# A change to a kernel

A Trainium2 kernel in Tile for eight cores. Each change is traced through the code before it is run; then its result is given, and at the end why.

## The inputs

From the reference program:

~~~python
D_MODEL = 1024
BATCH = 1
SEQ = 256
DEPTH = 1
DEC_BATCH = 1
DEC_SEQ = 2048
PAST_LEN = 512
GRID_W = 64
N_HEADS = 4
HEAD_DIM = 64
V_DIM = 2 * HEAD_DIM
ATTN_WIDTH = N_HEADS * V_DIM
QK_WIDTH = N_HEADS * 2 * HEAD_DIM
N_FOUR_GROUPS = 4
FOUR_GROUP = 128
FOUR_WIDTH = N_FOUR_GROUPS * FOUR_GROUP
PROJ_WIDTH = 2 * QK_WIDTH + ATTN_WIDTH + FOUR_WIDTH
MIX_WIDTH = ATTN_WIDTH + FOUR_WIDTH
D_FF = 4 * D_MODEL
ROPE_BASE = 10000.0
ROPE_AXIS_DIM = HEAD_DIM // 2
Q_BLOCK = 128
EPS = 1e-6
kernel_name = "hybrid_diffattn_fnet_prefix_dit_step"
_drawn_inputs = setup_float32
def setup_float32(seed: int = 0) -> dict:
    key = jax.random.key(0)
    ks = jax.random.split(key, 24)
    f32 = jnp.float32
    nrm = lambda k, shape, s: (jax.random.normal(k, shape, f32) * s)
    return {
        'x_prompt': nrm(ks[0], (BATCH, SEQ, D_MODEL), 1.0),
        'x_sample': nrm(ks[1], (DEC_BATCH, DEC_SEQ, D_MODEL), 1.0),
        'c': nrm(ks[2], (DEC_BATCH, D_MODEL), 1.0),
        'cache_k': nrm(ks[3], (DEC_BATCH, DEPTH, PAST_LEN, N_HEADS, 2, HEAD_DIM), 1.0),
        'cache_v': nrm(ks[4], (DEC_BATCH, DEPTH, PAST_LEN, N_HEADS, V_DIM), 1.0),
        'c_ctx': nrm(ks[5], (D_MODEL,), 1.0),
        'w_mod': nrm(ks[6], (DEPTH, D_MODEL, 6 * D_MODEL), 0.5 * D_MODEL ** -0.5),
        'b_mod': nrm(ks[7], (DEPTH, 6 * D_MODEL), 0.02),
        'norm1_g': 1.0 + nrm(ks[8], (DEPTH, D_MODEL), 0.02),
        'w_in': nrm(ks[9], (DEPTH, D_MODEL, PROJ_WIDTH), D_MODEL ** -0.5),
        'q_norm_g': 1.0 + nrm(ks[10], (DEPTH, HEAD_DIM), 0.02),
        'k_norm_g': 1.0 + nrm(ks[11], (DEPTH, HEAD_DIM), 0.02),
        'lambda_q1': nrm(ks[12], (DEPTH, HEAD_DIM), 0.1),
        'lambda_k1': nrm(ks[13], (DEPTH, HEAD_DIM), 0.1),
        'lambda_q2': nrm(ks[14], (DEPTH, HEAD_DIM), 0.1),
        'lambda_k2': nrm(ks[15], (DEPTH, HEAD_DIM), 0.1),
        'subln_g': 1.0 + nrm(ks[16], (DEPTH, V_DIM), 0.02),
        'w_four': nrm(ks[17], (DEPTH, N_FOUR_GROUPS, FOUR_GROUP, FOUR_GROUP), FOUR_GROUP ** -0.5),
        'w_out': nrm(ks[18], (DEPTH, MIX_WIDTH, D_MODEL), MIX_WIDTH ** -0.5),
        'norm2_g': 1.0 + nrm(ks[19], (DEPTH, D_MODEL), 0.02),
        'w1': nrm(ks[20], (DEPTH, D_MODEL, D_FF), D_MODEL ** -0.5),
        'w2': nrm(ks[21], (DEPTH, D_FF, D_MODEL), D_FF ** -0.5),
    }
def setup_float32(seed=0):
    import zlib
    import numpy as np
    out = dict(_drawn_inputs(seed))
    spreads = {}
    factors = {'cache_k': 4.783,
     'cache_v': 4.024,
     'norm1_g': 3.117,
     'q_norm_g': 8.0,
     'k_norm_g': 2.759,
     'lambda_q1': 8.0,
     'lambda_k1': 3.667,
     'lambda_q2': 64.0,
     'lambda_k2': 8.0,
     'subln_g': 23.943,
     'norm2_g': 6.17}
    for name, (base, spread) in spreads.items():
        noise = np.random.default_rng([zlib.crc32(name.encode()), seed]).standard_normal(out[name].shape)
        drawn = base * np.exp(spread * noise) if base else spread * noise
        out[name] = __import__('jax').numpy.asarray(drawn.astype(out[name].dtype))
    for name, factor in factors.items():
        out[name] = (out[name] * factor).astype(out[name].dtype)
    return out
def setup_inputs():
    return {k: jnp.asarray(v).astype(jnp.bfloat16) for k, v in setup_float32(0).items()}
~~~

## The kernel

This version passes the check below. Parts that the changes do not touch are left out, as marked.

~~~python
import math
import numpy as np
import ml_dtypes
from concourse import mybir
import concourse.bass as bass
from concourse.masks import make_identity
BF = mybir.dt.bfloat16
F32 = mybir.dt.float32
HF = mybir.dt.float16
ACTF = mybir.ActivationFunctionType
OP = mybir.AluOpType
AX = mybir.AxisListType
G8 = [list(range(8))]
EPS = 1e-6
LAM_INIT = 0.8 - 0.6 * math.exp(-0.3 * 0)
def input_shard_spec():
    hd = ("core_a", "core_b")
# ... lines 18 to 26 left out
def _tables():
# ... lines 28 to 32 left out
        for par in range(2):
# ... lines 34 to 45 left out
    dft = np.zeros((2, 128, 2, 2, 4, 2, 256), np.float64)
    cc = np.arange(4)
# ... lines 48 to 56 left out
    dftp = np.zeros((2, 128, 2, 2, 128), np.float64)
# ... lines 58 to 65 left out
    dch = np.stack([np.cos(ang), np.sin(ang)], 1) / math.sqrt(128)
# ... lines 67 to 70 left out
def kernel(tc, ins, outs):
# ... lines 72 to 74 left out
    pid = nc.partition_id()
    head = pid // 2
    half = pid % 2
# ... lines 78 to 80 left out
    dft_d = nc.inline_tensor(dft_np, name="dft_tab")
    dftp_d = nc.inline_tensor(dftp_np, name="dftp_tab")
    dch_d = nc.inline_tensor(dch_np, name="dch_tab")
    import contextlib
    with contextlib.ExitStack() as st:
        P = st.enter_context(tc.sbuf_pool(name="cst", bufs=1))
        W = st.enter_context(tc.sbuf_pool(name="wk", bufs=2))
        PS = st.enter_context(tc.psum_pool(name="ps", bufs=2))
        PA = st.enter_context(tc.psum_pool(name="pa", bufs=1))
        R1 = st.enter_context(tc.sbuf_pool(name="r1", bufs=1))
        R2 = st.enter_context(tc.sbuf_pool(name="r2", bufs=1))
        R3 = st.enter_context(tc.sbuf_pool(name="r3", bufs=1))
        KB = 1024
        place = {
            "win": (R1, 0), "wm": (R1, 32 * KB), "xt": (R1, 44 * KB), "xp": (R1, 48 * KB), "xo": (R1, 52 * KB),
            "xpT": (R1, 54 * KB), "hT": (R1, 58 * KB), "hpT": (R1, 62 * KB), "snd_kq": (R1, 66 * KB),
            "snd_v": (R1, 72 * KB), "snd_f": (R1, 76 * KB),
            "wo": (R1, 64 * KB), "hid": (R1, 64 * KB), "rx_yp": (R1, 16 * KB), "ysp": (R1, 32 * KB),
            "dft": (R2, 0), "rx_kq": (R2, 16 * KB), "rx_v": (R2, 22 * KB), "rx_f": (R2, 26 * KB),
            "Ke0": (R2, 30 * KB), "Ke1": (R2, 35 * KB), "VE": (R2, 47 * KB),
            "Qe0": (R2, 42 * KB), "Qe1": (R2, 44 * KB), "feo": (R2, 52 * KB + 512), "eo0": (R2, 56 * KB + 512),
            "eo1": (R2, 58 * KB + 512), "rx_kv": (R2, 60 * KB + 512),
            "mixT": (R3, 0), "h2": (R3, 0), "snd_a": (R3, 4608), "rx_a": (R3, 4608 + 2048),
            "snd_c": (R3, 4608 + 4096), "rx_c": (R3, 4608 + 4096 + 2560), "x2T": (R3, 4608),
        }
        for j_ in range(8):
            place[f"w1_{j_}"] = (R1, 8 * KB * j_)
            place[f"w2_{j_}"] = (R2, 8 * KB * j_)
        def T(shape, dt=BF, name=None):
            if name in place:
                pl, off = place[name]
# ... lines 112 to 120 stand in the diff
        ones = T([128, 128], BF, "ones")
        v.memset(ones[:], 1.0)
        epsT = T([128, 1], F32, "epsT")
        v.memset(epsT[:], EPS)
        ident16 = T([128, 128], HF, "ident16")
        v.tensor_copy(ident16[:], ident[:])
        def rsqrt(out_ap, in_ap, inv_n):
            ln = W.tile([128, 288], F32, name="ln", tag="ln")
            n = in_ap.free_size()
            s.activation(ln[:, 0:n], in_ap, ACTF.Ln, scale=inv_n, bias=epsT[:])
# ... lines 131 to 136 stand in the diff
        dma2(out=vr[0:8, :], in_=ins["c"][0].rearrange("(k p) -> k p", p=128))
# ... lines 138 to 149 stand in the diff
            dma(out=wm[:, 2 * j:2 * j + 2, :], in_=wmd[:, 2 * j:2 * j + 2, :])
        win = T([128, 8, 2048], BF, "win")
        wind = ins["w_in"][0].rearrange("(k p) n -> p k n", p=128)
# ... lines 153 to 191 stand in the diff
            v.memset(bones[m * 64:(m + 1) * 64, m * 64:(m + 1) * 64], 1.0)
        ptv = PS.tile([128, 1024], BF, name="tp", tag="tp", bufs=2)
        t.transpose(ptv[:, 0:35], vr[:, :], ident[0:35, 0:35])
        vt = T([128, 35], F32, "vt")
        v.tensor_copy(vt[:], ptv[:, 0:35])
        ev = T([128, 16], F32, "ev")
        s.activation(ev[:], vt[:, 0:16], ACTF.Exp, scale=-1.0)
        v.tensor_scalar(ev[:], ev[:], 1.0, None, op0=OP.add)
        v.reciprocal(ev[:], ev[:])
# ... lines 201 to 244 stand in the diff
            pt = PS.tile([128, 1024], BF, name="tp", tag="tp", bufs=2)
            ptv_ = pt[:, 0:8 * np_].rearrange("p (k n) -> p k n", k=8)
            for k in range(8):
                t.transpose(ptv_[:, k, :], src[:, k * 128:(k + 1) * 128], ident[0:np_, 0:np_])
            return ptv_, dst
        for j in range(2):
            a, d = transpose_rows(xt[:, j, :], 128, xT[:, :, j * 128:(j + 1) * 128])
            (v.tensor_copy if j else s.copy)(d, a)
        def rstd_b(sq, n, name):
            pst = PS.tile([128, 512], F32, name="mm", tag="mm", bufs=2)
            for k in range(8):
                t.matmul(pst[:, 0:n], lhsT=ones[:], rhs=sq[:, k, 0:n], start=(k == 0), stop=(k == 7))
            rb = W.tile([128, 288], BF, name="rb", tag="rb")
            rsqrt(rb[:, 0:n], pst[:, 0:n], 1.0 / 1024)
            return rb
        hT = T([128, 8, 256], HF, "hT")
        hpT = T([128, 8, 256], HF, "hpT")
        def norm_rows(src, dst, c):
            sq = tmp([128, 8, 288], BF, "sq")
            v.tensor_tensor(sq[:, :, 0:256], src[:, :, 0:256], src[:, :, 0:256], op=OP.mult)
# ... lines 265 to 274 stand in the diff
        rx_v = T([128, 8, 256], BF, "rx_v")
        snd_f = T([128, 8, 256], BF, "snd_f")
        rx_f = T([128, 8, 256], BF, "rx_f")
        def rms_heads(ps_ap, ng, out_ap):
            sq_ = tmp([128, 8, 64], F32, "sqp")
            s.activation(sq_[:, 0:ng, :], ps_ap, ACTF.Square)
            ss = W.tile([128, 8], F32, name="ssh", tag="ssh")
            v.reduce_sum(ss[:, 0:ng], sq_[:, 0:ng, :], axis=AX.X)
            rs = W.tile([128, 8], F32, name="rsh", tag="rsh")
            rsqrt(rs[:, 0:ng], ss[:, 0:ng], 1.0 / 64)
            v.tensor_tensor(out_ap, ps_ap, rs[:, 0:ng].unsqueeze(2).to_broadcast([128, ng, 64]), op=OP.mult)
        kqv = snd_kq[:].rearrange("p (h x) f -> p h x f", x=2)
        for sec in (1, 0):
            pk_ = PS.tile([128, 2, 2, 256], F32, name="sT", tag="sT", bufs=2)
            for hp in range(2):
                for h in range(2):
                    c0 = sec * 512 + (2 * hp + h) * 128
                    for k in range(8):
                        t.matmul(pk_[:, hp, h, :], lhsT=win[:, k, c0:c0 + 128], rhs=hT[:, k, :],
                                 start=(k == 0), stop=(k == 7))
                pp = pk_[:, hp].rearrange("p h n -> p (h n)")
                sqh = tmp([128, 512], F32, "sqh")
                s.activation(sqh[:], pp, ACTF.Square)
                ssb = PS.tile([128, 512], F32, name="mm", tag="mm", bufs=2)
                t.matmul(ssb[:], lhsT=bones[:], rhs=sqh[:], start=True, stop=True)
                lnh = tmp([128, 512], F32, "lnh")
                s.activation(lnh[:], ssb[:], ACTF.Ln, scale=1.0 / 64, bias=epsT[:])
                rst = tmp([128, 512], F32, "rst")
                s.activation(rst[:], lnh[:], ACTF.Exp, scale=-0.5)
                kn = tmp([128, 512], HF, "kn")
                v.scalar_tensor_tensor(kn[:], pp, gcol[:, sec:sec + 1], rst[:], op0=OP.mult, op1=OP.mult)
                pr = PS.tile([128, 512], F32, name="tpr", tag="tp", bufs=2)
                t.matmul(pr[:], lhsT=rot[:], rhs=kn[:], start=True, stop=True)
                t1 = tmp([128, 512], HF, "t1")
                t2 = tmp([128, 512], HF, "t2")
                def h2(ap):
                    return ap.rearrange("p (h n) -> p h n", h=2)
                def tab(j):
                    return rope[:, j:j + 1, :].to_broadcast([128, 2, 256])
                v.tensor_tensor(h2(t1[:]), h2(kn[:]), tab(0), op=OP.mult)
                v.tensor_tensor(h2(t2[:]), h2(pr[:]), tab(1), op=OP.mult)
                if sec == 1:
                    v.tensor_tensor(kqv[:, 2 * hp:2 * hp + 2, 0, 0:256], h2(t1[:]), h2(t2[:]), op=OP.add)
                    s.copy(kqv[:, 2 * hp:2 * hp + 2, 1, 0:256], kqv[:, 2 * hp:2 * hp + 2, 0, 0:256])
                else:
# ... lines 320 to 331 stand in the diff
                for k in range(8):
                    t.matmul(pp[:], lhsT=hT[:, k, par * 128:(par + 1) * 128],
                             rhs=win[:, k, sec * 512:(sec + 1) * 512], start=(k == 0), stop=(k == 7))
# ... lines 335 to 388 stand in the diff
            t.transpose(pt[:, j * 128:(j + 1) * 128], ck[:, j, :], ident[:])
        v.tensor_copy(KTc[:], pt[:, 0:512])
        snd_a = T([128, 8, 128], BF, "snd_a")
        rx_a = T([128, 8, 128], BF, "rx_a")
        snd_c = T([128, 8, 160], BF, "snd_c")
        rx_c = T([128, 8, 160], BF, "rx_c")
        mb = T([128, 2, 64], HF, "mb")
        v.memset(mb[:], 0.0)
        def max_units(qsel, nqt, chunks, mxc):
            def unit(qt, j):
                ch = chunks[j]
                w = ch[0].free_size()
                sp = PS.tile([128, 2, 2, 256], F32, name="sT", tag="sT", bufs=2)
                sp = sp[:].rearrange("p a b c -> p a (b c)")
                for m in range(2):
                    t.matmul(sp[:, m, 0:w], lhsT=qsel(qt, m), rhs=ch[m],
                             start=True, stop=True)
                v.reduce_max(mxc[:, qt, :, j], sp[:, :, 0:w], axis=AX.X)
            return [(lambda a=qt, b=j: unit(a, b)) for qt in range(nqt) for j in range(len(chunks))]
        def put_max(mxc, nqt, nch, Q0, Q1):
            mm_ = W.tile([128, 2, 2], F32, name="mmx", tag="mmx")
            v.reduce_max(mm_[:, 0:nqt, :], mxc[:, 0:nqt, :, 0:nch], axis=AX.X)
            v.tensor_scalar(mb[:, 0:nqt, :].rearrange("p q (a b) -> p q a b", a=2)[:, :, :, 0], mm_[:, 0:nqt, :], -1.0, None, op0=OP.mult)
            tpm = PS.tile([128, 1024], HF, name="tp", tag="tp", bufs=2)
            for qt in range(nqt):
                t.transpose(tpm[0:64, qt * 128:(qt + 1) * 128], mb[:, qt, :], ident16[:])
            v.tensor_copy(Q0, tpm[0:1, 0:nqt * 128])
            v.tensor_copy(Q1, tpm[32:33, 0:nqt * 128])
        def soft_block(Qe, q0, nqt, Ke, Vx, nkt, dests, extra, stat=None):
            wq = nqt * 128
            acc = [PS.tile([128, 512], F32, name="mm", tag="mm", bufs=2) for _ in range(nqt)]
            pend = None
            def av(pt_, k0):
                for i in range(2):
                    kt = k0 + i
                    for m in range(2):
                        for qt in range(nqt):
                            t.matmul(acc[qt][:, m * 129:(m + 1) * 129], lhsT=pt_[:, i, m, qt * 128:(qt + 1) * 128],
                                     rhs=Vx[:, kt, 0:129], start=(kt == 0 and m == 0), stop=(kt == nkt - 1),
                                     skip_group_check=True)
# ... lines 429 to 442 left out
            for qt in range(nqt):
                ac = acc[qt]
# ... lines 445 to 447 left out
                if stat is not None:
                    v.tensor_scalar(stat[:, qt, 0:2], zz, 1e36, None, op0=OP.is_le)
                v.tensor_tensor(rz[:, 1:2], rz[:, 1:2], nlam[:], op=OP.mult)
                to = W.tile([128, 128], F32, name="to", tag="to")
                v.tensor_scalar(to[:], ac[:, 129:257], rz[:, 1:2], None, op0=OP.mult)
                oo = W.tile([128, 128], F32, name="oo", tag="oo")
                v.scalar_tensor_tensor(oo[:], ac[:, 0:128], rz[:, 0:1], to[:], op0=OP.mult, op1=OP.add)
                sqo = W.tile([128, 128], F32, name="sqo", tag="sqo")
                sso = W.tile([128, 1], F32, name="sso", tag="sso")
                s.activation(sqo[:], oo[:], ACTF.Square, accum_out=sso[:])
                if stat is not None:
                    v.tensor_scalar(stat[:, qt, 2:3], sso[:], 3e38, None, op0=OP.is_le)
                rso = W.tile([128, 1], F32, name="rso", tag="rso")
                rsqrt(rso[:], sso[:], 1.0 / 128)
                on = W.tile([128, 128], BF, name="on", tag="on")
                v.tensor_scalar(on[:], oo[:], rso[:], None, op0=OP.mult)
                po = PS.tile([128, 1024], BF, name="tp", tag="tp", bufs=2)
                t.transpose(po[:, 0:128], on[:], ident[:])
                d, shp = dests[qt]
                src = po[:, 0:128]
# ... lines 468 to 473 stand in the diff
            v.tensor_copy(Qpe[m][0:64, :], QTp[m * 64:(m + 1) * 64, :])
            v.tensor_copy(Kpe[m][0:64, :], KTp[m * 64:(m + 1) * 64].rearrange("p a b -> p (a b)"))
            g.memset(Kpe[m][64:65, :], 1.0)
        mxp = T([128, 2, 2, 5], F32, "mxp")
        for u in max_units(lambda qt, m: QTp[m * 64:(m + 1) * 64, :], 1, [[KTp[m * 64:(m + 1) * 64].rearrange("p a b -> p (a b)") for m in range(2)]], mxp):
            u()
        put_max(mxp, 1, 1, Qpe[0][64:65, :], Qpe[1][64:65, :])
        soft_block([q[:] for q in Qpe], 0, 1, [k[:] for k in Kpe], VEp, 2, [(snd_c[:, :, 128:144], 8)], [])
        pg = PS.tile([128, 512], F32, name="mm", tag="mm", bufs=2)
        for j in range(2):
            t.matmul(pg[:, j * 128:(j + 1) * 128], lhsT=dch[:, j, :], rhs=wf[:], start=True, stop=True)
        gm = T([128, 4, 128], BF, "gm")
        for j in range(4):
            v.tensor_scalar(gm[:, j, :], pg[:, (j // 2) * 128:(j // 2 + 1) * 128], 1.0 if j % 2 == 0 else -1.0, None, op0=OP.mult)
        pf = PS.tile([128, 512], F32, name="mm", tag="mm", bufs=2)
        for j in range(2):
            t.matmul(pf[:, 0:256], lhsT=fpr[:, j, :], rhs=dftp[:, j, :], start=(j == 0), stop=(j == 1))
        uvp = T([128, 256], BF, "uvp")
        v.tensor_copy(uvp[:], pf[:, 0:256])
        pf2 = PS.tile([128, 512], F32, name="mm", tag="mm", bufs=2)
# ... lines 494 to 496 left out
        feo = T([128, 2, 4, 2, 128], BF, "feo")
        rfv = rx_f[:].rearrange("p r (a e) -> p r a e", a=2)
        v.tensor_tensor(feo[:, 0], rfv[:, 0:4], rfv[:, 4:8], op=OP.add)
        v.tensor_tensor(feo[:, 1], rfv[:, 0:4], rfv[:, 4:8], op=OP.subtract)
        for p in range(2):
            eo = T([128, 2, 2, 256], BF, f"eo{p}")
            for e in range(2):
                pe = PS.tile([128, 512], F32, name="mm", tag="mm", bufs=2)
                for c in range(4):
                    t.matmul(pe[:], lhsT=feo[:, p, c, e, :], rhs=dft[:, p, e, c, :], start=(c == 0), stop=(c == 3))
                (v.tensor_copy if e else s.copy)(eo[:, e].rearrange("p a b -> p (a b)"), pe[:])
            py = PS.tile([128, 512], F32, name="mm", tag="mm", bufs=2)
            for lh in range(2):
                oc, os_ = (0, 3) if lh == 0 else (1, 2)
                o = py[:, lh * 256:(lh + 1) * 256]
                t.matmul(o, lhsT=gm[:, 0, :], rhs=eo[:, 0, 0, :], start=True, stop=False)
                t.matmul(o, lhsT=gm[:, 3, :], rhs=eo[:, 0, 1, :], start=False, stop=False)
# ... lines 514 to 562 stand in the diff
        v.tensor_copy(okb[:], okr[:])
        pk = PS.tile([128, 512], F32, name="mm", tag="mm", bufs=2)
        t.matmul(pk[0:1, 0:1], lhsT=okb[:], rhs=ones[:, 0:1], start=True, stop=True)
        oki = T([1, 1], mybir.dt.int32, "oki")
# ... lines 567 to 573 stand in the diff
            cc.wait_inc(r0, 16, acquire=[rx_a[:]])
        mixT = T([128, 8, 288], BF, "mixT")
        v.tensor_copy(mixT[:, 0:4, 0:256], rx_a[:].rearrange("p (h x) i -> p h (x i)", x=2))
        rcv = rx_c[:].rearrange("p (h x) f -> p h x f", x=2)
        for par in range(2):
            v.tensor_copy(mixT[:, 4:8, par * 128:(par + 1) * 128].rearrange("p h (x i) -> p h x i", x=2),
                          rcv[:, :, :, par * 64:(par + 1) * 64])
        for j in range(2):
# ... lines 582 to 588 stand in the diff
                t.matmul(pp[:, 0:288], lhsT=wo[:, k, dm * 128:(dm + 1) * 128], rhs=mixT[:, k, :], start=(k == 0), stop=(k == 7))
            for (a0, a1, c) in ((0, 256, 0), (256, 288, 1)):
                v.scalar_tensor_tensor(x2T[:, dm, a0:a1], pp[:, a0:a1], modv[:, 16 + dm, c:c + 1], xT[:, dm, a0:a1],
                                       op0=OP.mult, op1=OP.add)
            s.activation(sq2[:, dm, :], x2T[:, dm, :], ACTF.Square)
        rb = rstd_b(sq2, 288, "r2")
        h2 = T([128, 8, 288], BF, "h2")
        for dm in range(8):
            hn = W.tile([128, 288], BF, name="hn2", tag="hn2")
            v.tensor_tensor(hn[:], x2T[:, dm, :], rb[:], op=OP.mult)
            for (a0, a1, c) in ((0, 256, 0), (256, 288, 1)):
                v.tensor_scalar(h2[:, dm, a0:a1], hn[:, a0:a1], A2[:, dm, c:c + 1], modv[:, 24 + dm, c:c + 1],
                                op0=OP.mult, op1=OP.add)
        W2 = [T([128, 4, 1024], BF, f"w2_{j}") for j in range(8)]
        for j in range(8):
            v.tensor_copy(W2[j][0:1, 0, 0:1], mixT[0:1, 0, 0:1])
            dma(out=W2[j][:], in_=ins["w2"][0].rearrange("(k p) n -> p k n", p=128)[:, 4 * j:4 * j + 4, :])
        hid = T([128, 32, 288], BF, "hid")
        for f in range(32):
            pp = PS.tile([128, 512], F32, name="mm", tag="mm", bufs=2)
            for k in range(8):
                t.matmul(pp[:, 0:288], lhsT=W1[f // 4][:, k, (f % 4) * 128:(f % 4 + 1) * 128], rhs=h2[:, k, :],
                         start=(k == 0), stop=(k == 7))
            rl = W.tile([128, 288], F32, name="rl", tag="rl")
            s.activation(rl[:], pp[:, 0:288], ACTF.Relu)
# ... lines 614 to 617 left out
        for q in range(4):
            ys = W.tile([128, 2, 256], BF, name="ys", tag="ys")
            ry = R1.tile([128, 8, 512], BF, name="ry", tag="ry", offset=0, bufs=2)
            for d2 in range(2):
                dm = 2 * q + d2
                pp = PS.tile([128, 512], F32, name="mm", tag="mm", bufs=2)
# ... lines 624 to 630 left out
                po = PS.tile([128, 1024], BF, name="tp", tag="tp", bufs=2)
# ... lines 632 to 636 left out
            with tc.collective(replica_groups=G8, shared_outs=[ry[:]], sems=1) as cc:
                (r0,) = cc.sems
                cc.remote_dma_broadcast_einops(ry[:], ys[:].rearrange("p a n -> p (a n)"), remote_sem=r0, repeat="R p f -> S p R f")
                cc.wait_inc(r0, 16, acquire=[ry[:]])
# ... lines 641 to 643 left out
        with tc.collective(replica_groups=G8, shared_outs=[rx_yp[:]], sems=1) as cc:
            (r0,) = cc.sems
            cc.remote_dma_broadcast_einops(rx_yp[:], ysp[:], remote_sem=r0, repeat="R p f -> S p R f")
            cc.wait_inc(r0, 16, acquire=[rx_yp[:]])
        o0 = outs[0][0].rearrange("(h o i) d -> h i o d", h=2, o=8)
        for hh in range(2):
            dma(out=o0[hh], in_=rx_yp[16 * hh:16 * hh + 16, :, :])
~~~

## The check

Each version is built for the chip and then run in the instruction-level simulator with its race detector on. The run must end, and the outputs must be finite and agree with the reference within bounds. A version can fail by a data race, a semaphore race, a deadlock, NaN or inf, wrong values, a read of memory that it has not written, or a refusal by the build. The simulator fills memory that was never written with NaN and refuses most reads of bytes that still belong to an earlier tile. Tile gives a tile its slot at its first write; tiles of one tag take their slots in the order in which the code first writes them, while other ready work may be reordered; a deadlock over slots is found when the kernel is built. The race detector takes semaphore waits and drains, with what follows from them, as order. Queue order serves between TensorE's matmuls and transposes, except in the row-tile case below; on another engine it does not order a compute instruction's write after an earlier compute instruction's read, whatever the distance. It also counts as data races, when nothing orders them, two engines on one PSUM bank and 32-partition quadrant, reads included; two matmuls from different row tiles of one tiling mode into one bank and quadrant; and two Pool instructions in which different Q7 cores both read or both write the same 16 partitions, the cores being counted from each operand's start partition. A wait on an engine's compute instruction covers its earlier compute instructions. Most reads of SBUF or PSUM bytes last written under another tensor's name are refused, padding included.

## Change 1, to the kernel above

~~~diff
--- before.py
+++ after.py
@@ -112,9 +112,9 @@
                 return pl.tile(shape, dt, name=name, tag=name, offset=off)
             return P.tile(shape, dt, name=name, tag=name)
         def tmp(shape, dt, name):
-            off = {"sq": 30 * KB, "sqp": 40 * KB, "kn": 54 * KB, "t1": 56 * KB, "t2": 58 * KB, "qn": 54 * KB,
+            off = {"sq": 0, "sqp": 40 * KB, "kn": 54 * KB, "t1": 56 * KB, "t2": 58 * KB, "qn": 54 * KB,
                    "sqh": 40 * KB, "lnh": 36 * KB, "rst": 32 * KB}[name]
-            pl = R1 if name in ("sqh", "lnh", "rst") else R2
+            pl = R3 if name == "sq" else R1 if name in ("sqh", "lnh", "rst") else R2
             return pl.tile(shape, dt, name=name, tag=name, offset=off, bufs=1 if name == "sqp" else 2)
         ident = T([128, 128], BF, "ident")
         make_identity(nc, ident[:])
@@ -131,6 +131,7 @@
             s.activation(out_ap, ln[:, 0:n], ACTF.Exp, scale=-0.5)
         dma = nc.sync.dma_start
         dma2 = nc.scalar.dma_start
+        dma3 = nc.gpsimd.dma_start
         xt = T([128, 2, 1024], BF, "xt")
         dma(out=xt[:], in_=ins["x_sample"][0].rearrange("(i r) d -> i r d", r=2))
         vr = T([35, 128], BF, "vr")
@@ -138,12 +139,18 @@
         dma2(out=vr[8:16, :], in_=ins["c_ctx"][:].rearrange("(k p) -> k p", p=128))
         bm = T([1, 768], BF, "bm")
         dma2(out=bm[:], in_=ins["b_mod"][:, :])
-        dma2(out=vr[16:24, :], in_=ins["norm1_g"][0].rearrange("(k p) -> k p", p=128))
-        dma2(out=vr[24:32, :], in_=ins["norm2_g"][0].rearrange("(k p) -> k p", p=128))
-        dma2(out=vr[32:33, :], in_=ins["subln_g"][:, :])
+        dma3(out=vr[16:24, :], in_=ins["norm1_g"][0].rearrange("(k p) -> k p", p=128))
+        dma3(out=vr[24:32, :], in_=ins["norm2_g"][0].rearrange("(k p) -> k p", p=128))
+        dma3(out=vr[32:33, :], in_=ins["subln_g"][:, :])
         for j, nm in enumerate(("q_norm_g", "k_norm_g")):
             for m in range(2):
-                dma2(out=vr[33 + j:34 + j, 64 * m:64 * m + 64], in_=ins[nm][:, :])
+                dma3(out=vr[33 + j:34 + j, 64 * m:64 * m + 64], in_=ins[nm][:, :])
+        gq = T([128, 2, 64], BF, "gq")
+        dma3(out=gq[:, 0, :], in_=ins["q_norm_g"][0:1, :].to_broadcast([128, 64]))
+        dma3(out=gq[:, 1, :], in_=ins["k_norm_g"][0:1, :].to_broadcast([128, 64]))
+        lq = T([128, 4, 64], BF, "lq")
+        for j, nm in enumerate(("lambda_q1", "lambda_k1", "lambda_q2", "lambda_k2")):
+            dma3(out=lq[:, j, :], in_=ins[nm][0:1, :].to_broadcast([128, 64]))
         wm = T([128, 8, 768], BF, "wm")
         wmd = ins["w_mod"][0].rearrange("(k p) n -> p k n", p=128)
         for j in range(4):
@@ -153,39 +160,10 @@
         def load_sec(sec):
             dma(out=win[:, :, sec * 512:(sec + 1) * 512], in_=wind[:, :, sec * 512:(sec + 1) * 512])
         load_sec(1)
-        load_sec(0)
         rope = T([128, 2, 256], HF, "rope")
         dma(out=rope[:], in_=rope_d[bass.ds(pid, 1), :, :].squeeze(0).rearrange("p (a b) -> p a b", a=2))
         rot = T([128, 128], HF, "rot")
         dma(out=rot[:], in_=rot_d[:, :])
-        load_sec(2)
-        load_sec(3)
-        xp = T([128, 2, 1024], BF, "xp")
-        xpd = ins["x_prompt"][0].rearrange("(h i) d -> h i d", h=2)
-        dma(out=xp[:, 0, :], in_=xpd[bass.ds(half, 1), :, :].squeeze(0))
-        dma(out=xp[:, 1, :], in_=xpd[bass.ds(1 - half, 1), :, :].squeeze(0))
-        xo = T([32, 1024], BF, "xo")
-        xod = ins["x_prompt"][0].rearrange("(h o i) d -> o h i d", h=2, o=8)
-        for hh in range(2):
-            dma(out=xo[16 * hh:16 * hh + 16, :], in_=xod[bass.ds(pid, 1), hh, :, :].squeeze(0))
-        ck = T([128, 4, 128], BF, "ck")
-        dma(out=ck[:], in_=ins["cache_k"][0, 0].rearrange("(t p) a m d -> p t (a m d)", p=128))
-        VE = T([128, 20, 130], BF, "VE")
-        dma(out=VE[:, 0:4, 0:128], in_=ins["cache_v"][0, 0].rearrange("(t p) a e -> p t (a e)", p=128))
-        gq = T([128, 2, 64], BF, "gq")
-        dma(out=gq[:, 0, :], in_=ins["q_norm_g"][0:1, :].to_broadcast([128, 64]))
-        dma(out=gq[:, 1, :], in_=ins["k_norm_g"][0:1, :].to_broadcast([128, 64]))
-        lq = T([128, 4, 64], BF, "lq")
-        for j, nm in enumerate(("lambda_q1", "lambda_k1", "lambda_q2", "lambda_k2")):
-            dma(out=lq[:, j, :], in_=ins[nm][0:1, :].to_broadcast([128, 64]))
-        dch = T([128, 2, 128], BF, "dch")
-        dma(out=dch[:], in_=dch_d[:, :].rearrange("p (a b) -> p a b", a=2))
-        wf = T([128, 128], BF, "wf")
-        dma(out=wf[:], in_=ins["w_four"][0, 0])
-        dftp = T([128, 2, 256], BF, "dftp")
-        dma(out=dftp[:], in_=dftp_d[bass.ds(half, 1), :, :].squeeze(0).rearrange("p (a b) -> p a b", a=2))
-        dft = T([128, 2, 2, 4, 512], BF, "dft")
-        dma(out=dft[:], in_=dft_d[bass.ds(half, 1), :, :].squeeze(0).rearrange("p (a b c d) -> p a b c d", a=2, b=2, c=4))
         bones = T([128, 128], F32, "bones")
         v.memset(bones[:], 0.0)
         for m in range(2):
@@ -201,44 +179,10 @@
         sil = T([128, 8, 2], BF, "sil")
         v.tensor_tensor(sil[:].rearrange("p k c -> p c k"), vt[:, 0:16].rearrange("p (c k) -> p c k", c=2),
                         ev[:].rearrange("p (c k) -> p c k", c=2), op=OP.mult)
-        pm = PS.tile([128, 512], F32, name="mm", tag="mm", bufs=2)
-        for k in range(8):
-            for j in range(6):
-                t.matmul(pm[:, 2 * j:2 * j + 2], lhsT=wm[:, k, j * 128:(j + 1) * 128], rhs=sil[:, k, :],
-                         start=(k == 0 and j == 0), stop=False, skip_group_check=True)
-        for j in range(6):
-            t.matmul(pm[:, 2 * j:2 * j + 2], lhsT=bm[0:1, j * 128:(j + 1) * 128], rhs=ones[0:1, 0:2],
-                     start=False, stop=True, skip_group_check=True)
-        modl = T([128, 12], F32, "modl")
-        v.tensor_copy(modl[:], pm[:, 0:12])
-        mods = T([128, 8, 12], F32, "mods")
-        with tc.collective(replica_groups=G8, shared_outs=[mods[:]], sems=1) as cc:
-            (r0,) = cc.sems
-            cc.remote_dma_broadcast_einops(mods[:], modl[:], remote_sem=r0, repeat="R p f -> S p R f")
-            cc.wait_inc(r0, 16, acquire=[mods[:]])
-        modv = mods[:].rearrange("p r (j c) -> p (r j) c", c=2)
-        A1 = T([128, 8, 2], F32, "A1")
-        A2 = T([128, 8, 2], F32, "A2")
-        for (dst, o, go) in ((A1, 8, 16), (A2, 32, 24)):
-            v.tensor_scalar(dst[:], modv[:, o:o + 8, :], 1.0, None, op0=OP.add)
-            v.tensor_tensor(dst[:], dst[:], vt[:, go:go + 8].unsqueeze(2).to_broadcast([128, 8, 2]), op=OP.mult)
-        sub = T([128, 1], F32, "sub")
-        v.tensor_scalar(sub[:], vt[:, 32:33], 1.0 - LAM_INIT, None, op0=OP.mult)
-        lp = T([128, 2, 64], F32, "lp")
-        for j in range(2):
-            v.tensor_tensor(lp[:, j, :], lq[:, 2 * j, :], lq[:, 2 * j + 1, :], op=OP.mult)
-        ls = T([128, 2], F32, "ls")
-        v.reduce_sum(ls[:], lp[:], axis=AX.X)
-        s.activation(ls[:], ls[:], ACTF.Exp)
-        nlam = T([128, 1], F32, "nlam")
-        v.tensor_tensor(nlam[:], ls[:, 1:2], ls[:, 0:1], op=OP.subtract)
-        v.tensor_scalar(nlam[:], nlam[:], -LAM_INIT, None, op0=OP.add)
-        gqf = T([128, 2, 64], F32, "gqf")
-        g.tensor_scalar(gqf[:, 0, :], gq[:, 0, :], 0.125, None, op0=OP.mult)
-        g.tensor_copy(gqf[:, 1, :], gq[:, 1, :])
-        gcol = T([128, 2], F32, "gcol")
-        v.tensor_scalar(gcol[:, 0:1], vt[:, 33:34], 0.125, None, op0=OP.mult)
-        v.tensor_copy(gcol[:, 1:2], vt[:, 34:35])
+        Qe = [T([65, 1024], HF, f"Qe{m}") for m in range(2)]
+        Ke = [T([65, 2560], HF, f"Ke{m}") for m in range(2)]
+        for m in range(2):
+            g.memset(Ke[m][64:65, :], 1.0)
         xT = T([128, 8, 288], BF, "xT")
         xpT = T([128, 8, 256], BF, "xpT")
         def transpose_rows(src, np_, dst):
@@ -265,10 +209,76 @@
             rb = rstd_b(sq, 256, "r")
             hn = tmp([128, 8, 288], HF, "sq")
             v.tensor_tensor(hn[:, :, 0:256], src[:, :, 0:256], rb[:, 0:256].unsqueeze(1).to_broadcast([128, 8, 256]), op=OP.mult)
-            for k in range(8):
-                v.tensor_scalar(dst[:, k, :], hn[:, k, 0:256], A1[:, k, c:c + 1], modv[:, k, c:c + 1],
-                                op0=OP.mult, op1=OP.add)
-        norm_rows(xT, hT, 0)
+            def modulate():
+                for k in range(8):
+                    v.tensor_scalar(dst[:, k, :], hn[:, k, 0:256], A1[:, k, c:c + 1], modv[:, k, c:c + 1],
+                                    op0=OP.mult, op1=OP.add)
+            return modulate
+        mod_x = norm_rows(xT, hT, 0)
+        pm = PS.tile([128, 512], F32, name="mm", tag="mm", bufs=2)
+        for k in range(8):
+            for j in range(6):
+                t.matmul(pm[:, 2 * j:2 * j + 2], lhsT=wm[:, k, j * 128:(j + 1) * 128], rhs=sil[:, k, :],
+                         start=(k == 0 and j == 0), stop=False, skip_group_check=True)
+        for j in range(6):
+            t.matmul(pm[:, 2 * j:2 * j + 2], lhsT=bm[0:1, j * 128:(j + 1) * 128], rhs=ones[0:1, 0:2],
+                     start=False, stop=True, skip_group_check=True)
+        modl = T([128, 12], F32, "modl")
+        v.tensor_copy(modl[:], pm[:, 0:12])
+        mods = T([128, 8, 12], F32, "mods")
+        with tc.collective(replica_groups=G8, shared_outs=[mods[:]], sems=1) as cc:
+            (r0,) = cc.sems
+            cc.remote_dma_broadcast_einops(mods[:], modl[:], remote_sem=r0, repeat="R p f -> S p R f")
+            for sec in (0, 2):
+                g.tensor_copy(win[0:1, 0, sec * 512:sec * 512 + 1], modl[0:1, 0:1])
+            load_sec(0)
+            load_sec(2)
+            load_sec(3)
+            cc.wait_inc(r0, 16, acquire=[mods[:]])
+        xp = T([128, 2, 1024], BF, "xp")
+        xpd = ins["x_prompt"][0].rearrange("(h i) d -> h i d", h=2)
+        dma(out=xp[:, 0, :], in_=xpd[bass.ds(half, 1), :, :].squeeze(0))
+        dma(out=xp[:, 1, :], in_=xpd[bass.ds(1 - half, 1), :, :].squeeze(0))
+        xo = T([32, 1024], BF, "xo")
+        xod = ins["x_prompt"][0].rearrange("(h o i) d -> o h i d", h=2, o=8)
+        for hh in range(2):
+            dma(out=xo[16 * hh:16 * hh + 16, :], in_=xod[bass.ds(pid, 1), hh, :, :].squeeze(0))
+        ck = T([128, 4, 128], BF, "ck")
+        dma(out=ck[:], in_=ins["cache_k"][0, 0].rearrange("(t p) a m d -> p t (a m d)", p=128))
+        VE = T([128, 20, 130], BF, "VE")
+        dma(out=VE[:, 0:4, 0:128], in_=ins["cache_v"][0, 0].rearrange("(t p) a e -> p t (a e)", p=128))
+        dch = T([128, 2, 128], BF, "dch")
+        dma(out=dch[:], in_=dch_d[:, :].rearrange("p (a b) -> p a b", a=2))
+        wf = T([128, 128], BF, "wf")
+        dma(out=wf[:], in_=ins["w_four"][0, 0])
+        dftp = T([128, 2, 256], BF, "dftp")
+        dma(out=dftp[:], in_=dftp_d[bass.ds(half, 1), :, :].squeeze(0).rearrange("p (a b) -> p a b", a=2))
+        dft = T([128, 2, 2, 4, 512], BF, "dft")
+        dma(out=dft[:], in_=dft_d[bass.ds(half, 1), :, :].squeeze(0).rearrange("p (a b c d) -> p a b c d", a=2, b=2, c=4))
+        modv = mods[:].rearrange("p r (j c) -> p (r j) c", c=2)
+        A1 = T([128, 8, 2], F32, "A1")
+        A2 = T([128, 8, 2], F32, "A2")
+        for (dst, o, go) in ((A1, 8, 16), (A2, 32, 24)):
+            v.tensor_scalar(dst[:], modv[:, o:o + 8, :], 1.0, None, op0=OP.add)
+            v.tensor_tensor(dst[:], dst[:], vt[:, go:go + 8].unsqueeze(2).to_broadcast([128, 8, 2]), op=OP.mult)
+        sub = T([128, 1], F32, "sub")
+        v.tensor_scalar(sub[:], vt[:, 32:33], 1.0 - LAM_INIT, None, op0=OP.mult)
+        lp = T([128, 2, 64], F32, "lp")
+        for j in range(2):
+            v.tensor_tensor(lp[:, j, :], lq[:, 2 * j, :], lq[:, 2 * j + 1, :], op=OP.mult)
+        ls = T([128, 2], F32, "ls")
+        v.reduce_sum(ls[:], lp[:], axis=AX.X)
+        s.activation(ls[:], ls[:], ACTF.Exp)
+        nlam = T([128, 1], F32, "nlam")
+        v.tensor_tensor(nlam[:], ls[:, 1:2], ls[:, 0:1], op=OP.subtract)
+        v.tensor_scalar(nlam[:], nlam[:], -LAM_INIT, None, op0=OP.add)
+        gqf = T([128, 2, 64], F32, "gqf")
+        v.tensor_scalar(gqf[:, 0, :], gq[:, 0, :], 0.125, None, op0=OP.mult)
+        v.tensor_copy(gqf[:, 1, :], gq[:, 1, :])
+        gcol = T([128, 2], F32, "gcol")
+        v.tensor_scalar(gcol[:, 0:1], vt[:, 33:34], 0.125, None, op0=OP.mult)
+        v.tensor_copy(gcol[:, 1:2], vt[:, 34:35])
+        mod_x()
         snd_kq = T([128, 8, 384], HF, "snd_kq")
         rx_kq = T([128, 8, 384], HF, "rx_kq")
         snd_v = T([128, 8, 256], BF, "snd_v")
@@ -320,12 +330,12 @@
                     v.tensor_tensor(kqv[:, 2 * hp:2 * hp + 2, :, 256:384],
                                     t1[:].rearrange("p (h x n) -> p h x n", h=2, x=2),
                                     t2[:].rearrange("p (h x n) -> p h x n", h=2, x=2), op=OP.add)
-        def send(sb, rb_, pat):
-            with tc.collective(replica_groups=G8, shared_outs=[rb_[:]], sems=1) as cc:
+        def send(sb, rb_, pat, stream):
+            with tc.collective(stream=stream, replica_groups=G8, shared_outs=[rb_[:]], sems=1) as cc:
                 (r0,) = cc.sems
                 cc.remote_dma_broadcast_einops(rb_[:], sb[:], remote_sem=r0, rearrange=pat)
                 cc.wait_inc(r0, 16, acquire=[rb_[:]])
-        send(snd_kq, rx_kq, "R p S f -> S p R f")
+        send(snd_kq, rx_kq, "R p S f -> S p R f", "kq")
         for sec, dst, rb_ in ((2, snd_v, rx_v), (3, snd_f, rx_f)):
             for par in range(2):
                 pp = PS.tile([128, 512], F32, name="mm", tag="mm", bufs=2)
@@ -335,54 +345,10 @@
                 dv = dst[:].rearrange("p (h x) f -> p h x f", x=2)
                 pv_ = pp[:].rearrange("p (h n) -> p h n", h=4)
                 s.copy(dv[:, :, 0, par * 128:(par + 1) * 128], pv_)
-                g.tensor_copy(dv[:, :, 1, par * 128:(par + 1) * 128], dv[:, :, 0, par * 128:(par + 1) * 128])
-            send(dst, rb_, "R p S f -> S p R f")
-        for j in range(2):
-            a, d = transpose_rows(xp[:, j, :], 128, xpT[:, :, j * 128:(j + 1) * 128])
-            s.copy(d, a)
-        a, d = transpose_rows(xo[:, :], 32, xT[:, :, 256:288])
-        v.tensor_copy(d, a)
-        norm_rows(xpT, hpT, 1)
-        gtab = T([128, 4, 64], F32, "gtab")
-        for w in range(4):
-            g.tensor_copy(gtab[:, w, :], gqf[:, w // 2, :])
-        qkp = T([128, 2, 256], HF, "qkp")
-        VEp = T([128, 2, 130], BF, "VEp")
-        fpr = T([128, 2, 128], BF, "fpr")
-        KTp = T([128, 2, 128], HF, "KTp")
-        QTp = T([128, 128], HF, "QTp")
-        snd_kv = T([128, 256], BF, "snd_kv")
-        rx_kv = T([128, 8, 256], BF, "rx_kv")
-        winv = win[:].rearrange("p k (s n) -> p k s n", s=4)
-        for j in range(2):
-            pp = PS.tile([128, 512], F32, name="mm", tag="mm", bufs=2)
-            for k in range(8):
-                t.matmul(pp[:], lhsT=hpT[:, k, j * 128:(j + 1) * 128],
-                         rhs=winv[:, k, :, bass.ds(head * 128, 128)], start=(k == 0), stop=(k == 7))
-            qn = tmp([128, 8, 64], HF, "qn")
-            rms_heads(pp[:, 0:256].rearrange("p (h d) -> p h d", h=4), 4, qn[:, 0:4, :])
-            v.tensor_tensor(qkp[:, j, :].rearrange("p (h d) -> p h d", h=4), qn[:, 0:4, :], gtab[:], op=OP.mult)
-            s.copy(VEp[:, j, 0:128], pp[:, 256:384])
-            s.copy(fpr[:, j, :], pp[:, 384:512])
-            pt = PS.tile([128, 1024], HF, name="tp", tag="tp", bufs=2)
-            t.transpose(pt[:, 0:128], qkp[:, j, 128:256], ident16[:])
-            if j == 0:
-                t.transpose(pt[:, 128:256], qkp[:, j, 0:128], ident16[:])
-                v.tensor_copy(QTp[:], pt[:, 128:256])
-                v.tensor_copy(snd_kv[:, 0:128], qkp[:, 0, 128:256])
-                v.tensor_copy(snd_kv[:, 128:256], VEp[:, 0, 0:128])
-            v.tensor_copy(KTp[:, j, :], pt[:, 0:128])
-        v.memset(VEp[:, :, 128:129], 1.0)
-        with tc.collective(replica_groups=G8, shared_outs=[rx_kv[:]], sems=1) as cc:
-            (r0,) = cc.sems
-            cc.remote_dma_broadcast_einops(rx_kv[:], snd_kv[:], remote_sem=r0, repeat="R p f -> S p R f")
-            cc.wait_inc(r0, 16, acquire=[rx_kv[:]])
-        ko = outs[2].rearrange("a b (x i) h m d -> i (a b h) x (m d)", x=2)
-        vo = outs[3].rearrange("a b (x i) h e -> i (a b h) x e", x=2)
-        rxk = rx_kv[:].rearrange("p (h x) f -> p h x f", x=2)
-        for hd in range(4):
-            dma(out=ko[:, hd], in_=rxk[:, hd, :, 0:128])
-            dma(out=vo[:, hd], in_=rxk[:, hd, :, 128:256])
+                v.tensor_copy(dv[:, :, 1, par * 128:(par + 1) * 128], dv[:, :, 0, par * 128:(par + 1) * 128])
+            send(dst, rb_, "R p S f -> S p R f", f"vf{sec}")
+        gt = T([1, 1], BF, "gt")
+        g.tensor_copy(gt[:], snd_f[0:1, 0, 0:1])
         KTc = T([128, 512], HF, "KTc")
         pt = PS.tile([128, 1024], BF, name="tp", tag="tp", bufs=2)
         for j in range(4):
@@ -468,6 +434,81 @@
                 if shp:
                     src = src.rearrange("p (o i) -> p o i", o=shp)
                 v.tensor_scalar(d, src, sub[:], None, op0=OP.mult)
+        for m in range(2):
+            v.tensor_copy(Ke[m][0:64, 0:512], KTc[m * 64:(m + 1) * 64, :])
+            v.tensor_copy(Qe[m][0:64, :].rearrange("p (r n) -> p r n", r=8), rx_kq[m * 64:(m + 1) * 64, :, 256:384])
+            v.tensor_copy(Ke[m][0:64, 512:2560].rearrange("p (r n) -> p r n", r=8), rx_kq[m * 64:(m + 1) * 64, :, 0:256])
+        v.memset(VE[:, :, 128:129], 1.0)
+        v.tensor_copy(VE[:, 4:20, 0:128], rx_v[:].rearrange("p r (a e) -> p (r a) e", a=2))
+        chunks = [[KTc[m * 64:(m + 1) * 64, :] for m in range(2)]]
+        for j in range(4):
+            chunks.append([rx_kq[m * 64:(m + 1) * 64, 2 * j:2 * j + 2, 0:256] for m in range(2)])
+        mxs = [T([128, 2, 2, 5], F32, f"mxs{b}") for b in range(2)]
+        stat = T([128, 8, 3], F32, "stat")
+        def attend(nch, st_):
+            units = [max_units(lambda qt, m, b=b: rx_kq[m * 64:(m + 1) * 64, 2 * b + qt, 256:384], 2, chunks[0:nch], mxs[b % 2])
+                     for b in range(4)]
+            def ready(b):
+                put_max(mxs[b % 2], 2, nch, Qe[0][64:65, b * 256:(b + 1) * 256], Qe[1][64:65, b * 256:(b + 1) * 256])
+            for u in units[0]:
+                u()
+            ready(0)
+            yield
+            for b in range(4):
+                ext = list(units[b + 1]) + [lambda b_=b + 1: ready(b_)] if b < 3 else []
+                soft_block([q[:] for q in Qe], b * 256, 2, [k[:] for k in Ke], VE, 20,
+                           [(snd_a[:, 2 * b + qt, :], 0) for qt in range(2)], ext,
+                           stat=st_[:, 2 * b:2 * b + 2, :] if st_ is not None else None)
+                for u in ext:
+                    u()
+        run = attend(1, stat)
+        next(run)
+        for j in range(2):
+            a, d = transpose_rows(xp[:, j, :], 128, xpT[:, :, j * 128:(j + 1) * 128])
+            s.copy(d, a)
+        a, d = transpose_rows(xo[:, :], 32, xT[:, :, 256:288])
+        v.tensor_copy(d, a)
+        norm_rows(xpT, hpT, 1)()
+        gtab = T([128, 4, 64], F32, "gtab")
+        for w in range(4):
+            g.tensor_copy(gtab[:, w, :], gqf[:, w // 2, :])
+        qkp = T([128, 2, 256], HF, "qkp")
+        VEp = T([128, 2, 130], BF, "VEp")
+        fpr = T([128, 2, 128], BF, "fpr")
+        KTp = T([128, 2, 128], HF, "KTp")
+        QTp = T([128, 128], HF, "QTp")
+        snd_kv = T([128, 256], BF, "snd_kv")
+        rx_kv = T([128, 8, 256], BF, "rx_kv")
+        winv = win[:].rearrange("p k (s n) -> p k s n", s=4)
+        for j in range(2):
+            pp = PS.tile([128, 512], F32, name="mm", tag="mm", bufs=2)
+            for k in range(8):
+                t.matmul(pp[:], lhsT=hpT[:, k, j * 128:(j + 1) * 128],
+                         rhs=winv[:, k, :, bass.ds(head * 128, 128)], start=(k == 0), stop=(k == 7))
+            qn = tmp([128, 8, 64], HF, "qn")
+            rms_heads(pp[:, 0:256].rearrange("p (h d) -> p h d", h=4), 4, qn[:, 0:4, :])
+            v.tensor_tensor(qkp[:, j, :].rearrange("p (h d) -> p h d", h=4), qn[:, 0:4, :], gtab[:], op=OP.mult)
+            s.copy(VEp[:, j, 0:128], pp[:, 256:384])
+            s.copy(fpr[:, j, :], pp[:, 384:512])
+            pt = PS.tile([128, 1024], HF, name="tp", tag="tp", bufs=2)
+            t.transpose(pt[:, 0:128], qkp[:, j, 128:256], ident16[:])
+            if j == 0:
+                t.transpose(pt[:, 128:256], qkp[:, j, 0:128], ident16[:])
+                v.tensor_copy(QTp[:], pt[:, 128:256])
+                v.tensor_copy(snd_kv[:, 0:128], qkp[:, 0, 128:256])
+                v.tensor_copy(snd_kv[:, 128:256], VEp[:, 0, 0:128])
+            v.tensor_copy(KTp[:, j, :], pt[:, 0:128])
+        v.memset(VEp[:, :, 128:129], 1.0)
+        with tc.collective(stream="kv", replica_groups=G8, shared_outs=[rx_kv[:]], sems=1) as cc:
+            (r0,) = cc.sems
+            cc.remote_dma_broadcast_einops(rx_kv[:], snd_kv[:], remote_sem=r0, repeat="R p f -> S p R f")
+            cc.wait_inc(r0, 16, acquire=[rx_kv[:]])
+        ko = outs[2].rearrange("a b (x i) h m d -> i (a b h) x (m d)", x=2)
+        vo = outs[3].rearrange("a b (x i) h e -> i (a b h) x e", x=2)
+        rxk = rx_kv[:].rearrange("p (h x) f -> p h x f", x=2)
+        for hd in range(4):
+            dma(out=ko[:, hd], in_=rxk[:, hd, :, 0:128])
+            dma(out=vo[:, hd], in_=rxk[:, hd, :, 128:256])
         Qpe = [T([65, 128], HF, f"Qpe{m}") for m in range(2)]
         Kpe = [T([65, 256], HF, f"Kpe{m}") for m in range(2)]
         for m in range(2):
@@ -514,49 +555,21 @@
                 t.matmul(o, lhsT=gm[:, oc, :], rhs=eo[:, 1, 0, :], start=False, stop=False)
                 t.matmul(o, lhsT=gm[:, os_, :], rhs=eo[:, 1, 1, :], start=False, stop=True)
             v.tensor_copy(snd_c[:, :, p * 64:(p + 1) * 64], py[:].rearrange("p (r i) -> p r i", r=8))
-        with tc.collective(replica_groups=G8, shared_outs=[rx_c[:]], sems=1) as cc:
+        with tc.collective(stream="c", replica_groups=G8, shared_outs=[rx_c[:]], sems=1) as cc:
             (r0,) = cc.sems
             cc.remote_dma_broadcast_einops(rx_c[:], snd_c[:], remote_sem=r0, rearrange="R p S f -> S p R f")
             cc.wait_inc(r0, 16, acquire=[rx_c[:]])
         wo = T([128, 8, 1024], BF, "wo")
-        gate = feo[0:1, 0, 0, 0, 0:1]
+        gate = gt[:]
         for k0 in range(0, 8, 4):
-            v.tensor_copy(wo[0:1, k0, 0:1], gate)
+            g.tensor_copy(wo[0:1, k0, 0:1], gate)
             dma(out=wo[:, k0:k0 + 4, :], in_=ins["w_out"][0].rearrange("(k p) n -> p k n", p=128)[:, k0:k0 + 4, :])
         W1 = [T([128, 8, 512], BF, f"w1_{j}") for j in range(8)]
         for j in range(8):
-            v.tensor_copy(W1[j][0:1, 0, 0:1], gate)
+            g.tensor_copy(W1[j][0:1, 0, 0:1], gate)
             dma(out=W1[j][:], in_=ins["w1"][0].rearrange("(k p) n -> p k n", p=128)[:, :, j * 512:(j + 1) * 512])
-        Qe = [T([65, 1024], HF, f"Qe{m}") for m in range(2)]
-        Ke = [T([65, 2560], HF, f"Ke{m}") for m in range(2)]
-        for m in range(2):
-            g.memset(Ke[m][64:65, :], 1.0)
-            v.tensor_copy(Ke[m][0:64, 0:512], KTc[m * 64:(m + 1) * 64, :])
-            v.tensor_copy(Qe[m][0:64, :].rearrange("p (r n) -> p r n", r=8), rx_kq[m * 64:(m + 1) * 64, :, 256:384])
-            v.tensor_copy(Ke[m][0:64, 512:2560].rearrange("p (r n) -> p r n", r=8), rx_kq[m * 64:(m + 1) * 64, :, 0:256])
-        v.memset(VE[:, :, 128:129], 1.0)
-        v.tensor_copy(VE[:, 4:20, 0:128], rx_v[:].rearrange("p r (a e) -> p (r a) e", a=2))
-        chunks = [[KTc[m * 64:(m + 1) * 64, :] for m in range(2)]]
-        for j in range(4):
-            chunks.append([rx_kq[m * 64:(m + 1) * 64, 2 * j:2 * j + 2, 0:256] for m in range(2)])
-        mxs = [T([128, 2, 2, 5], F32, f"mxs{b}") for b in range(2)]
-        stat = T([128, 8, 3], F32, "stat")
-        def attend(nch, st_):
-            units = [max_units(lambda qt, m, b=b: rx_kq[m * 64:(m + 1) * 64, 2 * b + qt, 256:384], 2, chunks[0:nch], mxs[b % 2])
-                     for b in range(4)]
-            def ready(b):
-                put_max(mxs[b % 2], 2, nch, Qe[0][64:65, b * 256:(b + 1) * 256], Qe[1][64:65, b * 256:(b + 1) * 256])
-            for u in units[0]:
-                u()
-            ready(0)
-            for b in range(4):
-                ext = list(units[b + 1]) + [lambda b_=b + 1: ready(b_)] if b < 3 else []
-                soft_block([q[:] for q in Qe], b * 256, 2, [k[:] for k in Ke], VE, 20,
-                           [(snd_a[:, 2 * b + qt, :], 0) for qt in range(2)], ext,
-                           stat=st_[:, 2 * b:2 * b + 2, :] if st_ is not None else None)
-                for u in ext:
-                    u()
-        attend(1, stat)
+        for _ in run:
+            pass
         okr = T([128, 1], F32, "okr")
         v.tensor_reduce(okr[:], stat[:], axis=AX.XY, op=OP.min)
         okb = T([128, 1], BF, "okb")
@@ -567,7 +580,8 @@
         v.tensor_copy(oki[:], pk[0:1, 0:1])
         nok = nc.values_load(oki[0:1, 0:1], min_val=0, max_val=128)
         with tc.If(nok < 128):
-            attend(5, None)
+            for _ in attend(5, None):
+                pass
         with tc.collective(replica_groups=G8, shared_outs=[rx_a[:]], sems=1) as cc:
             (r0,) = cc.sems
             cc.remote_dma_broadcast_einops(rx_a[:], snd_a[:], remote_sem=r0, rearrange="R p S f -> S p R f")
@@ -582,7 +596,7 @@
             v.tensor_copy(mixT[:, 4 * j:4 * j + 4, 256:288].rearrange("p h (x i) -> p h x i", x=2),
                           rcv[:, :, :, 128 + 16 * j:144 + 16 * j])
         x2T = T([128, 8, 288], F32, "x2T")
-        sq2 = tmp([128, 8, 288], BF, "sq")
+        sq2 = T([128, 8, 288], BF, "sq2")
         for dm in range(8):
             pp = PS.tile([128, 512], F32, name="mm", tag="mm", bufs=2)
             for k in range(8):
~~~

### Trace

1. Hunks in order.
   - `tmp`: tag "sq" moves from R2 at 30 KB to R3 at 0, with two slots of 4608 B.
   - `dma3` on the Pool queue: the small `vr` rows, `gq` and `lq`.
   - Most loads move behind the first collective.
   - `Qe` and `Ke` are declared early, with `g.memset(Ke[m][64:65, :], 1.0)` there.
   - `norm_rows` returns `modulate`.
   - The `pm` block (tag "mm") and `mods` move below it. `g.tensor_copy(win[0:1, 0, sec * 512:...])` gates sections 0 and 2.
   - `gqf` goes from Pool to VectorE.
   - `send` gets streams, and `dv` copies go from Pool to VectorE.
   - `gt` is a new [1,1] tile.
   - The prompt work moves below `attend`, now a generator with one `yield`.
   - The `wo` and `W1` gates go to Pool and read `gt`.
   - `sq2` becomes its own tile in P.

2. R3 addresses. Slot 0 of "sq" is 0..4608 and slot 1 is 4608..9216. `mixT` and `h2` are 0..4608, `snd_a` 4608..6656, `rx_a` 6656..8704, `snd_c` 8704..11264, `rx_c` 11264..13824. So slot 1 covers `snd_a`, `rx_a` and 512 B of `snd_c`. Is any of these written before "sq" is finished? The order is sq (slot 0) and hn (slot 1) for `xT`, then sq and hn for `xpT`. `next(run)` stops at `yield` after `ready(0)`, before any `soft_block`, so `snd_a` is unwritten when `norm_rows(xpT, hpT, 1)()` runs. `snd_c` is first written by the prompt's `soft_block`, later still. `rx_a` is named in `shared_outs` of the last attention collective. The use of the bytes is sequential, and Tile supplies the release waits. `x2T` (4608..13824) starts after `rx_a` and `rx_c` are read, and `sq2` is now outside R3.

3. R2 addresses. `Ke0` is 30..35 KB, `Ke1` 35..40, `sqp` 40..42, `Qe0` 42..44, `Qe1` 44..46, `VE` from 47. The old "sq" at 30..39 KB would have lain over `Ke`; the new offset removes that. "kn", "t1" and "t2" sit at 54..60 KB, and `qn` reuses 54..56 after them. `feo` at 52.5 KB is written after both. No two live ranges meet here.

4. R1 during the delayed matmuls. `wm` is 32..44 KB, and `rst`, `lnh`, `sqh` at 32, 36 and 40 KB lie on it. They are first written in the `for sec in (1, 0)` loop, after the `pm` matmuls in code order. `wo` (64..80 KB) lies on `hpT`, `snd_kq`, `snd_v` and `snd_f`. All their uses precede the `wo` copies, and the generator's remaining steps read `rx_kq`, `KTc`, `Ke` and `VE` in R2 or P. So waiting for those releases makes no cycle.

5. PSUM slots. `rstd_b` takes one "mm" slot, then `pm` takes the next, then the projections. Units use "sT" and `ready` uses "tp". `acc` takes both "mm" slots inside one `soft_block`, and nothing else of that tag is opened by `ext`, whose units use "sT" and whose `ready` uses "tp". The `yield` falls outside any open accumulator. No slot cycle appears.

6. First writes of moved names. `gq` and `lq` are loaded before `gqf` and `lp` read them. `modv`, `A1` are closed over by `modulate` and are bound before `mod_x()`. hn holds its slot until then. `gt` is written from `snd_f[0:1, 0, 0:1]`, which `s.copy(dv[:, :, 0, ...])` wrote for h=0, x=0. `KTc` is filled before `attend` begins. `Ke` rows 0..63 and row 64 are filled before the first `soft_block` on them. `VE[:, 0:4, 0:128]` comes by DMA before its use, and columns 0..128 are all that `av` reads. No unwritten byte is read.

7. The win gates. `g.tensor_copy(win[0:1, 0, 0:1], modl[0:1, 0:1])` converts F32 to BF in SBUF, legal on Pool. `load_sec(0)` writes over that byte and so waits for it. Section 3 is ungated and disjoint. The gates only read `modl`. These settle.

8. Pool neighbours of the moved memset. The check counts as a race two Pool instructions in which different cores write the same 16 partitions, cores counted from the operand's start. `Ke[m][64:65, :]` starts at 64, so core 0 writes partition 64. A 128-partition write from partition 0 has core 4 on 64..79. Which Pool writes of full height stand near? After it: `gtab[:, w, :]`. Before it: `make_identity(nc, ident[:])`, if its fill and selection run on Pool; its body is not printed.

9. The later neighbour first. Between the memset and `gtab`, the Pool gate on `win` section 0 is followed by the `load_sec(0)` DMA that waits for it, the section-0 matmuls, `kqv`, and `send(snd_kq, ...)`. `gtab` also waits on VectorE's `gqf`, which stands behind `A1`, which needs `mods`. A wait on the Pool gate covers the memset, so this chain orders `gtab` after it if Pool keeps the written order, though Tile may reorder ready work.

10. The earlier neighbour. After `make_identity` the Pool queue holds only `dma3` issues to `vr`, `gq` and `lq`, then the memset. Those loads need nothing from `ident`. `Ke0` and `Ke1` are now the first tiles at 30..40 KB of R2, so their first write waits for no release. The constant fill has no input either. Nothing printed puts a wait on Pool between the two. The Trainium skill's GPSIMD page says that successive Pool instructions are no barrier: a core begins the next one once its own share is done. So core 0 may write partition 64 for `Ke` while core 4 still writes 64..79 of `ident`. Different bytes do not help, because the rule names partitions.

11. Was this pair separated before? The old `Ke` memsets stood after the "c" collective, and the old `Kpe` memsets after the kv collective, whose `snd_kv` follows from `gtab` and from transposes with `ident16`, itself a copy of `ident`. At the new place the `Ke` memsets stand ahead of both collectives. Queue order alone does not serve on Pool for different cores.

12. Remaining places. The `wo` and `W1` gates and `gt` start at partition 0 with one partition, core 0 on 0..15, the same core as any full-height write there. The `Kpe` memsets still follow the kv collective. `sq2` adds 4608 B to P. `sq2` is read by `rstd_b` with n=288 of 288, all written.

13. Weighing. The memory moves hold, slots give no cycle, and values are unchanged. The one open place is `g.memset(Ke[m][64:65, :], 1.0)` behind a full-height Pool write of `ident`, with no wait between. It rests on `make_identity` using Pool, which is not printed. If it does, the race is met at once, before any value is compared. The forecast is a data race on partitions 64..79, with a pass as the alternative.

Verdict before the run: it fails with a data race (chance of passing: 42 in 100).

### Result

The version passed the check.

## Why change 1 passed

A near version deadlocked:

~~~text
concourse.bass_interp.DeadlockException: Deadlock detected!
Tile wo_845 (needed by I-846, InstTensorCopy from kernel.py::563) is waiting for a slot of tag 'wo' (without tag= or offset=, a tile's tag is its name) of pool 'r1' (bufs=1); live tiles on the bytes of that tag's free slots: snd_f_349.
Tile ry_3239 (needed by I-3324, InstRemoteDMABroadcastHostgenTriggerAnt from kernel.py::649) is waiting for a slot of tag 'ry' (without tag= or offset=, a tile's tag is its name) of pool 'r1' (bufs=2); live tiles on the bytes of that tag's free slots: w1_0_850, w1_1_851.
[cut]
~~~

From that version to this one:

~~~diff
--- before.py
+++ after.py
@@ -348,4 +348,6 @@
                 v.tensor_copy(dv[:, :, 1, par * 128:(par + 1) * 128], dv[:, :, 0, par * 128:(par + 1) * 128])
             send(dst, rb_, "R p S f -> S p R f", f"vf{sec}")
+        gt = T([1, 1], BF, "gt")
+        g.tensor_copy(gt[:], snd_f[0:1, 0, 0:1])
         KTc = T([128, 512], HF, "KTc")
         pt = PS.tile([128, 1024], BF, name="tp", tag="tp", bufs=2)
@@ -559,5 +561,5 @@
             cc.wait_inc(r0, 16, acquire=[rx_c[:]])
         wo = T([128, 8, 1024], BF, "wo")
-        gate = snd_f[0:1, 0, 0:1]
+        gate = gt[:]
         for k0 in range(0, 8, 4):
             g.tensor_copy(wo[0:1, k0, 0:1], gate)
~~~

The place most likely to break was slot reuse on `R1` at 64 KB. There `wo` (16 KB, offset 64 KB) lies over `snd_f` (76 KB). In Tile, `wo` gets its slot at its first write, `g.tensor_copy(wo[0:1, k0, 0:1], gate)`, and that write needs `snd_f` released, which needs every reader of `snd_f` done.

In the near version `gate = snd_f[0:1, 0, 0:1]`, so the instruction that needs the slot is itself a reader of the tile that holds it. The message says so: `wo_845`, needed by `I-846`, an `InstTensorCopy`, waits for a slot of tag 'wo' while `snd_f_349` is live. The `ry` line, held by `w1_0_850` and `w1_1_851`, is likely a consequence: the matmuls that read `W1` also read `h2`, which needs `wo`.

The passing version copies the byte out early with `g.tensor_copy(gt[:], snd_f[0:1, 0, 0:1])` and gates on `gt`, a tile in `P`. The last reads of `snd_f` are then this copy and its send, both before `wo`. Values are unaffected, because the DMA overwrites the gated byte.

The run found no Pool race around the early `Ke` memset.

On a chip. No chip run of this version is shown, and a pass in the simulator leaves that open.

The trace in hindsight. Step 10 went wrong. It held that "Nothing printed puts a wait on Pool between the two" and built a race on `make_identity(nc, ident[:])`, a body it had not seen. The forecast assumed a full-height Pool write with nothing ordering it; the trace itself said the body was not printed, so by its own terms the verdict should not have rested there. What is printed shows only that the memset starts at partition 64 on one row. Which fact kept the pair apart, the printed code does not show.

Step 4 came near the real risk, saying of the region under `wo` "All their uses precede the `wo` copies", but it did not ask what the gate reads; step 1 said that the gates read `gt` and step 6 named `gt` as a written byte, and neither tied it to the release of `snd_f`. `gate = gt[:]` beside `place`, where `snd_f` (76 to 80 KB) lies inside the bytes of `wo` (64 to 80 KB), would have shown why `gt` exists.

Step 7's "Section 3 is ungated and disjoint" is right.

Step 11 names the wrong transposes: `snd_kv` is copied from `qkp` and `VEp`, whose input `hpT` depends on `ident` through `transpose_rows`, while the transposes of `qkp` with `ident16` only fill `KTp` and `QTp`.

To carry over. When a gating copy makes the first write of a tile placed over older tiles, check that its source is not one of those older tiles, since the copy would then wait for a release that needs the copy itself.
